# A change to a kernel

A Trainium2 kernel in raw Bass. Each change is traced through the code before it is run; then its result is given, and at the end why.

## The inputs

From the reference program:

~~~python
D_MODEL = 1024
BATCH = 1
SEQ = 2048
DEPTH = 1
DEC_BATCH = 1
DEC_SEQ = 64
PAST_LEN = 128
CHUNK = 64
MIX_WIDTH = D_MODEL
ATTN_WIDTH = MIX_WIDTH // 2
POOL_WIDTH = MIX_WIDTH - ATTN_WIDTH
HEAD_DIM = 64
N_HEADS = ATTN_WIDTH // HEAD_DIM
POOL_WINDOWS = (2, 4, 8, 16)
N_POOL_GROUPS = len(POOL_WINDOWS)
POOL_GROUP = POOL_WIDTH // N_POOL_GROUPS
POOL_HIST = max(POOL_WINDOWS) - 1
Q_BLOCK = 128
EPS = 1e-6
IN_COLS = 4 * ATTN_WIDTH + N_HEADS + 2 * POOL_WIDTH
kernel_name = "fox_pool_hybrid_stream_step"
_drawn_inputs = setup_inputs
def setup_inputs(seed: int = 0) -> dict:
    key = jax.random.key(seed)
    ks = jax.random.split(key, 20)
    f32 = jnp.float32
    D = D_MODEL
    nrm = lambda k, s: jax.random.normal(k, s, f32)
    return {
        "x_prompt": nrm(ks[0], (BATCH, SEQ, D)),
        "x_sample": nrm(ks[1], (DEC_BATCH, DEC_SEQ, D)),
        "c_prompt": nrm(ks[2], (BATCH, D)),
        "c_sample": nrm(ks[3], (DEC_BATCH, D)),
        "cache_k": nrm(ks[4], (DEPTH, DEC_BATCH, PAST_LEN, N_HEADS, HEAD_DIM)),
        "cache_v": nrm(ks[5], (DEPTH, DEC_BATCH, PAST_LEN, N_HEADS, HEAD_DIM)),
        "cache_logf": jax.nn.log_sigmoid(nrm(ks[6], (DEPTH, DEC_BATCH, PAST_LEN, N_HEADS)) + 2.0),
        "state_pool": nrm(ks[7], (DEPTH, DEC_BATCH, POOL_HIST, POOL_WIDTH)),
        "norm_g": 1.0 + 0.05 * nrm(ks[8], (DEPTH, D)),
        "w_ada": 0.3 * D ** -0.5 * nrm(ks[9], (DEPTH, D, 3 * D)),
        "b_ada": 0.02 * nrm(ks[10], (DEPTH, 3 * D)),
        "w_in": D ** -0.5 * nrm(ks[11], (DEPTH, D, IN_COLS)),
        "b_f": 0.1 * nrm(ks[12], (DEPTH, N_HEADS)),
        "w_pool": POOL_GROUP ** -0.5 * nrm(ks[13], (DEPTH, N_POOL_GROUPS, POOL_GROUP, POOL_GROUP)),
        "pool_scale": 1.0 + 0.1 * nrm(ks[14], (DEPTH, POOL_WIDTH)),
        "w_out": MIX_WIDTH ** -0.5 * nrm(ks[15], (DEPTH, MIX_WIDTH, D)),
        "final_g": 1.0 + 0.05 * nrm(ks[16], (D,)),
    }
def setup_inputs(seed=0):
    import zlib
    import numpy as np
    out = dict(_drawn_inputs(seed))
    spreads = {}
    factors = {'cache_k': 8.0, 'cache_v': 8.0, 'cache_logf': 8.0, 'state_pool': 8.0, 'pool_scale': 7.873}
    for name, (base, spread) in spreads.items():
        noise = np.random.default_rng([zlib.crc32(name.encode()), seed]).standard_normal(out[name].shape)
        drawn = base * np.exp(spread * noise) if base else spread * noise
        out[name] = __import__('jax').numpy.asarray(drawn.astype(out[name].dtype))
    for name, factor in factors.items():
        out[name] = (out[name] * factor).astype(out[name].dtype)
    return out
~~~

## The kernel

This version passes the check below. Parts that the changes do not touch are left out, as marked.

~~~python
from contextlib import ExitStack
import concourse.bass as bass
from concourse import mybir
F32 = mybir.dt.float32
F32R = mybir.dt.float32r
BF16 = mybir.dt.bfloat16
ALU = mybir.AluOpType
ACT = mybir.ActivationFunctionType
AX = mybir.AxisListType.X
P = 128
D = 1024
KT = D // P
SEQ = 2048
DEC = 64
PAST = 128
HEADS = 8
DH = 64
PAIRS = HEADS // 2
GROUPS = 4
WINDOWS = (2, 4, 8, 16)
HIST = 15
A = 512
T = SEQ + DEC
TC = T + PAST
NQ = SEQ // P
EPS = 1e-6
SCALE = 1.0 / 8.0
MASKED = -1e30
CHUNKS = [(0, 512), (512, 512), (1024, 512), (1536, 288), (1824, 288)]
NCH = len(CHUNKS)
COL_Q, COL_K, COL_V, COL_AG, COL_F = 0, A, 2 * A, 3 * A, 4 * A
COL_U = COL_F + HEADS
COL_PG = COL_U + A
ROW_CP, ROW_CS, ROW_G, ROW_B, ROW_PS, NROWS = 0, 8, 16, 24, 48, 52
class Scope(ExitStack):
    def __init__(self, nc, tag):
        super().__init__()
        self.nc, self.tag = nc, tag
    def sb(self, name, shape, dt=F32):
        return self.enter_context(self.nc.sbuf_tensor(f"{self.tag}_{name}", shape, dt))
    def ps(self, name, shape, dt=F32):
        return self.enter_context(self.nc.psum_tensor(f"{self.tag}_{name}", shape, dt))
    def sem(self, name):
        return self.enter_context(self.nc.semaphore(f"{self.tag}_{name}"))
def raw(x):
    return x.bitcast(F32)
class Tile:
    def __init__(self, n, kind, g):
        self.n, self.kind, self.g = n, kind, g
        base = {"K": COL_K, "Q": COL_Q, "U": COL_U, "PG": COL_PG, "AG": COL_AG}[kind]
        self.col = base + g * P
        self.split = kind in ("K", "Q")
class Chunk:
    def __init__(self, i, tile, c):
        self.i, self.tile, self.c = i, tile, c
        self.c0, self.n = CHUNKS[c]
class Use:
    def __init__(self, j, slots):
        self.j, self.slot, self.turn = j, j % slots, j // slots
TILE_ORDER = ([("K", 0), ("Q", 0)] + [(kind, g) for g in range(GROUPS) for kind in ("U", "PG")]
              + [(kind, g) for g in range(1, PAIRS) for kind in ("Q", "K")] + [("AG", g) for g in range(PAIRS)])
TILES = [Tile(n, kind, g) for n, (kind, g) in enumerate(TILE_ORDER)]
TILE_CHUNKS = [Chunk(NCH * t.n + c, t, c) for t in TILES for c in range(NCH)]
NT = NQ + 1
PARTS = [(p * 512, 512) for p in range(4)] + [(SEQ, DEC)]
NP = len(PARTS)
U_DEC = HIST + SEQ
U_ALL = U_DEC + HIST + DEC
ACC_RING, M_RING, F_RING, ROW_RING, HL_RING, D_RING = 5, 3, 2, 2, 2, 2
# ... lines 70 to 96 left out
PROJECT_EVENTS = project_events()
def uses(kinds, slots):
    found = [(kind, x) for kind, x in PROJECT_EVENTS if kinds(kind, x)]
    return {(kind, x.i if isinstance(x, Chunk) else x): Use(j, slots) for j, (kind, x) in enumerate(found)}
def chunk_in(kinds):
    return lambda kind, x: kind == "chunk" and x.tile.kind in kinds
M_USES = uses(lambda kind, x: kind in ("cache", "state", "f_sum", "f_turn", "k_rows", "mix", "tails"), M_RING)
F_EV = {}
# ... lines 105 to 110 left out
F_USES = {key: Use(j, F_RING) for key, j in F_EV.items()}
HL_EV = {}
# ... lines 113 to 119 left out
HL_USES = {key: Use(j, HL_RING) for key, j in HL_EV.items()}
ROW_EV = {}
# ... lines 122 to 124 left out
ROW_USES = {key: Use(j, ROW_RING) for key, j in ROW_EV.items()}
SPLIT_CHUNKS = [ch.i for ch in TILE_CHUNKS if ch.tile.split]
PLAIN_CHUNKS = [ch.i for ch in TILE_CHUNKS if not ch.tile.split]
K_CHUNKS = [ch.i for ch in TILE_CHUNKS if ch.tile.kind == "K"]
def stage_project(nc, io, keep, dram):
    ODD = [1.0 / n for n in (15, 13, 11, 9, 7, 5, 3)]
    NM = NT * HEADS
    VC = A + HEADS
    HALF = A // 2
    V_HALF = ((0, HALF + HEADS), (HALF + HEADS, VC))
    GATE_AT = 3
    with Scope(nc, "prj") as s:
        with Scope(nc, "ini") as a:
            ah = a.sb("ah", [P, KT, T])
            al = a.sb("al", [P, KT, T])
# ... lines 140 to 143 left out
        one_b = s.sb("one_b", [P, KT])
# ... lines 145 to 151 left out
        one = s.sb("one", [P, P])
# ... lines 153 to 209 left out
         d_step, d_ok, z_hi, z_lo, fill) = (s.sem(f"t_{n}") for n in names)
        of_out = [s.sem(f"of_out{n}") for n in range(F_RING)]
        row_out = [s.sem(f"row_out{n}") for n in range(ROW_RING)]
        hl_out = [s.sem(f"hl_out{n}") for n in range(HL_RING)]
        cols, ident = keep["cols"], keep["ident"]
        rows = ah[0:NROWS, KT - 1, 528:528 + P]
        slab = al[:, :, 0:2 * D]
        graw = ah[:, :, D:2 * D]
        vraw = ah[:, :, 0:VC]
        mrow = al[0:2, 0, 0:2 * D]
        grow = ah[0:2, 0, D:2 * D]
        gate_b = al[0:2, 1, D:2 * D]
        pair = sc[:, :].rearrange("p (w k) -> p k w", w=2)
        win = io["w_in"][0].rearrange("(k p) n -> p k n", p=P)
        wada = io["w_ada"][0].rearrange("(k p) n -> p k n", p=P)
        GATE_SLOT = (GATE_AT + 2) % 2
        ITEMS = NT + 1
        block = s.enter_context(nc.Block())
        def rows_of(t):
            return DEC if t == NQ else P
        def token_rows(name, t):
            return io[f"{name}_prompt"][0, 0, t * P:(t + 1) * P] if t < NQ else io[f"{name}_sample"][0, 0]
        def turn_slot(t):
            return t % 2 if t < GATE_AT + 2 else (t + 1) % 2
        def v_slot(t):
            return (t + 1) % 2
        def v_uses(t):
            return (t + 1) // 2
        def split_slots(t, even):
            v = vs[:, v_slot(t), :, :].rearrange("p (a g e) c -> p a g e c", a=2, e=2)
            return (v[:, :, :, 0, 0:DH], v[:, :, :, 1, DH:P]) if even else (v[:, :, :, 0, DH:P], v[:, :, :, 1, 0:DH])
        def heads(x):
            v = x.rearrange("p a (g e d) -> p a g e d", e=2, d=DH)
            return v[:, :, :, 0, :], v[:, :, :, 1, :]
        def v_full_of(t):
            return vf[:, v_slot(t), :].rearrange("p (a c) -> p a c", a=2)
        def u_pieces(c0, n):
            prompt = min(n, max(0, SEQ - c0))
            pieces = [(HIST + c0, 0, prompt)] if prompt else []
            return pieces + ([(U_DEC + HIST + c0 + prompt - SEQ, prompt, n - prompt)] if prompt < n else [])
        def k_blocks(ch):
            end = min(ch.n, SEQ - ch.c0)
            blocks = [(o, min(P, end - o)) for o in range(0, end, P)]
            return blocks + ([(end, ch.n - end)] if end < ch.n else [])
        def k_groups(ch):
            blocks = k_blocks(ch)
            whole = sum(1 for o, n in blocks if n == P)
            return [(0, P, whole)] + [(b, n, 1) for b, (o, n) in enumerate(blocks) if n < P]
        def k_dst(ch, b, n, count):
            off, _ = k_blocks(ch)[b]
            tok, ch_cols = ch.c0 + off, slice(ch.tile.g * 2, ch.tile.g * 2 + 2)
            if tok >= SEQ:
                return io["k_sample"][0, 0, tok - SEQ:tok - SEQ + n, ch_cols, :].rearrange("(b q) h d -> q b (h d)", b=1)
            return io["k_prompt"][0, 0, tok:tok + n * count, ch_cols, :].rearrange("(b q) h d -> q b (h d)", b=count)
        def row_dmas(key):
            kind, x = key
            return {"k_rows": len(k_groups(TILE_CHUNKS[x])) if kind == "k_rows" else 0, "z": 0, "tails": 1}[kind]
        def row_free(key):
            use = ROW_USES[key]
            return 16 * sum(row_dmas(k) for k, v in ROW_USES.items() if v.slot == use.slot and v.j < use.j)
        def row_z(key):
            before = [k for k, v in ROW_USES.items() if v.j == ROW_USES[key].j - ROW_RING and k[0] == "z"]
            return before[0][1][0] * NP + before[0][1][1] + 1 if before else 0
        def of_ags(use):
            return 16 * sum(1 for k, v in F_USES.items() if v.slot == use.slot and v.j < use.j
                            and k not in ("cache", "state") and TILE_CHUNKS[k].tile.kind == "AG")
        def of_before(use):
            return next((k for k, v in F_USES.items() if v.j == use.j - F_RING), None)
        def m_wait(eng, sem, key, ahead):
            eng.wait_ge(sem, M_USES[key].j + ahead)
        def store_v(sp, t):
            n, b = rows_of(t), v_slot(t)
            sp.wait_ge(vf_ok, t + 1)
            sp.dma_start(token_rows("v", t).rearrange("s h d -> s (h d)"), vf[0:n, b, :]).then_inc(v_out[b], 16)
            sp.wait_ge(vlo_ok, t + 2)
            sp.dma_start(dram["v"][t, 0:n, :], raw(vs[0:n, b, :, :]).rearrange("p h c -> p (h c)")).then_inc(vs_out[b], 16)
        def load_weights(sp, n):
            if n >= 1:
                sp.wait_ge(wt_lo, n)
            else:
                sp.wait_ge(xn_ok, NT)
            sp.dma_start(wraw[:, :, :], win[:, :, TILES[n].col:TILES[n].col + P]).then_inc(wt_in, 16)
        def store_chunk(sp, ch):
            t, cs = ch.tile, slice(ch.c0, ch.c0 + ch.n)
            if t.split:
                use = HL_USES[ch.i]
                name = "k" if t.kind == "K" else "q"
                sp.wait_ge(free_d, SPLIT_CHUNKS.index(ch.i) + 1)
                sp.dma_start(dram[name][t.g, 0, :, cs], raw(ohi[use.slot][:, 0:ch.n])).then_inc(hl_out[use.slot], 16)
                sp.dma_start(dram[name][t.g, 1, :, cs], raw(olo[use.slot][:, 0:ch.n])).then_inc(hl_out[use.slot], 16)
            elif t.kind == "AG":
                use = F_USES[ch.i]
                sp.wait_ge(free_a, PLAIN_CHUNKS.index(ch.i) + 1)
                sp.dma_start(dram["ag"][t.g, :, cs], of[use.slot][:, 0:ch.n]).then_inc(of_out[use.slot], 16)
        @block.sync
        def _(sp):
            small = [("c_prompt", ROW_CP, KT), ("c_sample", ROW_CS, KT), ("norm_g", ROW_G, KT),
                     ("b_ada", ROW_B, 24), ("pool_scale", ROW_PS, GROUPS)]
            for name, r, n in small:
                sp.dma_start(rows[r:r + n, :], io[name].rearrange("a (k p) -> (a k) p", p=P)).then_inc(rows_in, 16)
            for k in range(KT):
                sp.dma_start(slab[:, k, :], wada[:, k, 0:2 * D]).then_inc(ada_in[k], 16)
            for n, k in enumerate((slice(0, 4), slice(4, 8))):
                sp.dma_start(vraw[:, k, 0:HALF], win[:, k, COL_V:COL_V + HALF]).then_inc(vw_in[n], 16)
                sp.dma_start(vraw[:, k, HALF:HALF + HEADS], win[:, k, COL_F:COL_F + HEADS]).then_inc(vw_in[n], 16)
                sp.dma_start(vraw[:, k, HALF + HEADS:VC], win[:, k, COL_V + HALF:COL_V + A]).then_inc(vw_in[n], 16)
            sp.dma_start(vf[:, v_slot(-1), :], io["cache_v"][0, 0].rearrange("s h d -> s (h d)")).then_inc(cv_in, 16)
            sp.dma_start(bfb[:, :], io["b_f"][0].partition_broadcast(P)).then_inc(small_in, 16)
            sp.dma_start(pastf[:, :], io["cache_logf"][0, 0]).then_inc(small_in, 16)
            for k in range(0, KT, 2):
                sp.dma_start(graw[:, k:k + 2, :], wada[:, k:k + 2, 2 * D:]).then_inc(g_in, 16)
            sp.wait_ge(m_full, 1)
            sp.dma_start(gate_b, io["b_ada"][:, 2 * D:].partition_broadcast(2)).then_inc(gb_in, 16)
            b = v_slot(-1)
            sp.wait_ge(vlo_ok, 1)
            sp.dma_start(dram["v"][NT, :, :], raw(vs[:, b, :, :]).rearrange("p h c -> p (h c)")).then_inc(vs_out[b], 16)
            for t in range(NT):
                if t == GATE_AT:
                    sp.wait_ge(g_ok, 2)
                    sp.dma_start(dram["gate"][:, :], grow).then_inc(g_out, 16)
                if t == NT - 2:
                    load_weights(sp, 0)
                store_v(sp, t)
            sp.wait_ge(v_full, NT)
            sp.dma_start(of[F_USES["cache"].slot][:, :], io["cache_k"][0, 0].rearrange("s h d -> s (h d)")).then_inc(ck_in, 16)
            sp.dma_start(of[F_USES["state"].slot][0:HIST, :], io["state_pool"][0, 0]).then_inc(sp_in, 16)
            for kind, x in PROJECT_EVENTS:
                if kind == "weights":
                    load_weights(sp, x)
# ... lines 339 to 341 left out
                elif kind == "state":
# ... lines 343 to 350 left out
                    sp.dma_start(sa[:, 0:GROUPS * P].rearrange("p (g c) -> p g c", g=GROUPS),
                                 io["w_pool"][0].rearrange("g c d -> c g d")).then_inc(wp_in, 16)
                elif kind == "f_turn":
                    sp.wait_ge(f_ok, 1)
                    sp.dma_start(io["logf_prompt"][0, 0].rearrange("(t p) h -> p t h", p=P), lf[:, 0:NQ, :]).then_inc(f_out, 16)
                    sp.dma_start(io["logf_sample"][0, 0], lf[0:DEC, NQ, :]).then_inc(f_out, 16)
                    sp.wait_ge(f_part, 5)
                    m_wait(sp, m_free, ("f_turn", 0), 1)
                    hi, (lo, nhi, nlo) = raw(fhi[:, :, :]), (fr[:, i, :, :] for i in range(3))
                    for r, (q, k) in enumerate(((hi, None), (None, nhi), (lo, None), (None, nlo))):
                        for name, x in (("fq", q), ("fk", k)):
                            src = one[:, :] if x is None else x[:, 0, :]
                            sp.dma_start(dram[f"{name}p"][r].rearrange("h (t p) -> (h t) p", p=P), src).then_inc(f_out, 16)
                            src = one[0:HEADS, 0:DEC] if x is None else x[0:HEADS, 1, 0:DEC]
                            sp.dma_start(dram[f"{name}d"][r, :, 0:DEC], src).then_inc(f_out, 16)
                        src = one[0:HEADS, :] if k is None else k[HEADS:2 * HEADS, 1, :]
                        sp.dma_start(dram["fkd"][r, :, DEC:DEC + PAST], src).then_inc(f_out, 16)
                elif kind == "k_rows":
                    use = ROW_USES["k_rows", x.i]
# ... lines 370 to 373 left out
                elif kind == "z":
                    use, (g, p) = HL_USES[x], x
                    p0, w = PARTS[p]
                    sp.wait_ge(z_lo, g * NP + p + 1)
                    for part, src in enumerate((ohi, olo)):
                        sp.dma_start(dram["z"][part, PAIRS + g, :, p0:p0 + w], raw(src[use.slot][:, 0:w])).then_inc(hl_out[use.slot], 16)
                elif kind == "tails":
                    use = ROW_USES["tails", x]
                    m_wait(sp, m_free, ("tails", x), 1)
                    dst = io["pool_prompt"][0, 0] if x == 0 else io["pool_sample"][0, 0]
                    sp.dma_start(dst, row[use.slot][0:HIST, :]).then_inc(row_out[use.slot], 16)
            store_chunk(sp, TILE_CHUNKS[-1])
            sp.wait_ge(g_out, 16)
            sp.wait_ge(f_out, 16 * 22)
            for n in range(2):
                sp.wait_ge(hl_out[n], 32 * sum(1 for v in HL_USES.values() if v.slot == n))
                sp.wait_ge(of_out[n], 16 * sum(1 for k, v in F_USES.items() if v.slot == n and k not in ("cache", "state")
                                               and TILE_CHUNKS[k].tile.kind == "AG"))
                sp.wait_ge(row_out[n], 16 * sum(row_dmas(k) for k, v in ROW_USES.items() if v.slot == n))
        @block.gpsimd
        def _(pool):
            pool.memset(ident[:, :], 0.0).then_inc(const, 1)
            pool.memset(keep["mask"][:, :], 0.0).then_inc(const, 1)
            pool.memset(one[:, :], 1.0).then_inc(const, 1)
            pool.wait_ge(const, 3)
# ... lines 399 to 404 left out
            pool.wait_ge(const, 6)
            pool.tensor_copy(keep["identb"][:, :], ident[:, :]).then_inc(const, 1)
            pool.memset(fx[:, :, :], 0.0).then_inc(fill, 1)
            for g, w in enumerate(WINDOWS):
# ... lines 409 to 418 left out
                                   ALU.subtract).then_inc(wt_lo, 1)
        @block.tensor
        def _(pe):
            def turn(t):
                n, b = rows_of(t), turn_slot(t)
                pe.wait_ge(xn_ok, t + 1)
                if t == GATE_AT + 2:
                    pe.wait_ge(hf_ok, KT * t)
                elif t == GATE_AT + 3:
                    pe.wait_ge(g_ok, 2)
                elif t >= 2:
                    pe.wait_ge(hf_ok, KT * (t - 1))
                for k in range(KT):
                    mm = pe.transpose(xps[b][:, k * P:k * P + n], xn[0:n, t % 2, k * P:(k + 1) * P], ident[0:n, 0:n])
                mm.then_inc(xturn, 1)
            def gate():
                pe.wait_ge(g_in, 64)
                pe.wait_ge(hf_ok, KT * (GATE_AT + 1))
                for n in range(2):
                    for k in range(KT):
                        mm = pe.matmul(xps[GATE_SLOT][0:2, n * 512:(n + 1) * 512], pair[:, k, :], graw[:, k, n * 512:(n + 1) * 512],
                                       start=(k == 0), stop=(k == KT - 1))
                mm.then_inc(g_full, 1)
            def value(t):
                n = rows_of(t)
                pe.wait_ge(lo_ok, t + 1)
                if t >= 2:
                    pe.wait_ge(vlo_ok, t)
                ts = slice(t * P, t * P + n)
                for k in range(KT):
                    if t == 0:
                        pe.wait_ge(w_lo, k + 1)
                    for h, w in ((hhi, vhi_w), (hhi, vlo_w), (hlo, vhi_w)):
                        for half, (a0, a1) in enumerate(V_HALF):
                            mm = pe.matmul(vps[t % 2][0:n, half, 0:a1 - a0], h[:, k, ts], w[:, k, a0:a1],
                                           start=(k == 0 and h is hhi and w is vhi_w), stop=(k == KT - 1 and h is hlo))
                mm.then_inc(v_full, 1)
            pe.wait_ge(rows_in, 80)
            pe.wait_ge(const, 4)
            pe.transpose(ada[0][:, 0:NROWS], rows[:, :], ident[0:NROWS, 0:NROWS]).then_inc(turned, 1)
            pe.wait_ge(silu_ok, 1)
            for k in range(KT):
                pe.wait_ge(ada_in[k], 16)
                for n in range(4):
                    mm = pe.matmul(ada[n][0:2, :], pair[:, k, :], slab[:, k, n * 512:(n + 1) * 512],
                                   start=(k == 0), stop=(k == KT - 1))
            mm.then_inc(m_full, 1)
            turn(0)
            pe.wait_ge(m_row, 4)
            for n in range(2 * KT):
                mm = pe.transpose(ada[0][:, 2 * n:2 * n + 2], mrow[:, n * P:(n + 1) * P], ident[0:2, 0:2])
            mm.then_inc(m_col, 1)
            turn(1)
            for t in range(NT):
                if t == GATE_AT:
                    gate()
                if t + 2 < NT:
                    turn(t + 2)
                value(t)
            for kind, x in PROJECT_EVENTS:
# ... lines 479 to 512 left out
                elif kind == "f_sum":
                    pe.wait_ge(f_ok, 2)
                    NF = NQ * HEADS
# ... lines 516 to 520 left out
                elif kind == "f_turn":
                    m_wait(pe, m_free, ("f_sum", 0), 1)
                    pe.transpose(bank[:, 0:P], fs[:, 0:P], ident[:, :])
                    pe.transpose(bank[0:2 * HEADS, P:2 * P], fs[:, P:P + 2 * HEADS], ident[:, :]).then_inc(m_done, 1)
                elif kind == "k_rows":
                    pe.wait_ge(kf_ok, K_CHUNKS.index(x.i) + 1)
# ... lines 527 to 544 left out
        def _(act):
            def load_x(t):
                if t >= NT:
                    return
                n = rows_of(t)
                if t >= 2:
                    act.wait_ge(xn_ok, t - 1)
                src = io["x_prompt"][0, t * P:(t + 1) * P, :] if t < NQ else io["x_sample"][0]
                act.dma_start(xt[0:n, t % 2, :], src).then_inc(x_in[t % 2], 16)
            def square(t):
                n = rows_of(t)
                act.wait_ge(x_in[t % 2], 16 * (t // 2 + 1))
                if t >= 1:
                    act.wait_ge(sq, t)
                act.activation(junk[0:n, :], xt[0:n, t % 2, :], ACT.Square, accum_out=st[0:n, 0, t:t + 1]).then_inc(sq, 1)
            def root(t):
                n = rows_of(t)
                act.wait_ge(var, 2 * t + 2)
                act.activation(st[0:n, 3, t:t + 1], st[0:n, 2, t:t + 1], ACT.Sqrt).then_inc(rs, 1)
            def norm(t):
                n = rows_of(t)
                if t >= 2:
                    act.wait_ge(xturn, t - 1)
                act.wait_ge(nr, 3 * t + 3)
                act.activation(xn[0:n, t % 2, :], xt[0:n, t % 2, :], ACT.Copy, scale=st[0:n, 5, t:t + 1]).then_inc(xn_ok, 1)
                load_x(t + 2)
            def high(t):
                n = rows_of(t)
                act.wait_ge(hf_ok, KT * (t + 1))
                if t == KT:
                    act.wait_ge(g_out, 16)
                act.activation(hhi[:, :, t * P:t * P + n], hf[:, t % 2, :].rearrange("p (k c) -> p k c", k=KT)[:, :, 0:n],
                               ACT.Copy).then_inc(hi_ok, 1)
            def values(t):
                n, b = rows_of(t), v_slot(t)
                if t >= 0:
                    src = vps[t % 2][0:n, :, 0:HALF]
                    act.wait_ge(v_full, t + 1)
                    if t >= 1:
                        act.wait_ge(v_out[b], 16 * (v_uses(t) - (b == 0)))
                    act.activation(v_full_of(t)[0:n], src, ACT.Copy).then_inc(vf_ok, 1)
                else:
                    act.wait_ge(cv_in, 16)
                    src = v_full_of(t)
                if t >= 1:
                    act.wait_ge(vs_out[b], 16 * v_uses(t))
                for d, x in zip(split_slots(t, True), heads(src)):
                    last = act.activation(d[0:n], x, ACT.Copy)
                last.then_inc(vhi_ok, 1)
            def weights(n):
                act.wait_ge(wt_in, 16 * (n + 1))
                if n >= 2:
                    act.wait_ge(full, NCH * (n - 1))
                act.activation(whi[n % 2][:, :, :], wraw[:, :, :], ACT.Copy).then_inc(wt_hi, 1)
            load_x(0)
            load_x(1)
            act.wait_ge(cols_ok, 1)
            act.activation(sc[:, :], cols[:, ROW_CP:ROW_CP + 2 * KT], ACT.Silu).then_inc(silu_ok, 1)
            for t in range(2):
                square(t)
                root(t)
                norm(t)
            square(2)
            root(2)
            for k in range(KT):
                if k % 4 == 0:
                    act.wait_ge(vw_in[k // 4], 48)
                act.activation(vhi_w[:, k, :], vraw[:, k, :], ACT.Copy).then_inc(w_hi, 1)
            act.wait_ge(m_full, 1)
            for n in range(2):
                act.activation(mrow[:, n * 512:(n + 1) * 512], ada[n][0:2, :], ACT.Copy).then_inc(m_row, 1)
            norm(2)
            square(3)
            root(3)
            high(0)
            values(-1)
            for t in range(NT):
                if t + 3 < NT:
                    norm(t + 3)
                if t + 1 < NT:
# ... lines 625 to 631 left out
            act.wait_ge(f_step, 3)
            act.activation(lx[:, 1, :], lx[:, 0, :], ACT.Exp, scale=-1.0).then_inc(f_exp, 1)
            mixed = 0
            for kind, x in PROJECT_EVENTS:
                if kind == "weights":
                    weights(x)
                elif kind == "chunk":
# ... lines 639 to 649 left out
                    if t.kind == "K":
                        act.activation(of[use.slot][:, 0:x.n], src, ACT.Copy).then_inc(kf_ok, 1)
                    elif t.kind == "AG":
                        act.activation(of[use.slot][:, 0:x.n], src, ACT.Silu).then_inc(free_a, 1)
# ... lines 654 to 665 left out
                    if t.split:
                        use = HL_USES[x.i]
                        if use.turn:
                            act.wait_ge(hl_out[use.slot], 32 * use.turn)
                        act.activation(ohi[use.slot][:, 0:x.n], src, ACT.Copy, scale=SCALE if t.kind == "Q" else 1.0).then_inc(split_hi, 1)
                elif kind == "cache":
                    use = HL_USES["cache"]
                    m_wait(act, m_done, ("cache", 0), 1)
                    if use.turn:
                        act.wait_ge(hl_out[use.slot], 32 * use.turn)
                    act.activation(ohi[use.slot][:, :], mps[M_USES["cache", 0].slot][:, :], ACT.Copy).then_inc(z_hi, 1)
                elif kind == "f_turn":
                    m_wait(act, m_done, ("f_turn", 0), 1)
                    act.wait_ge(v_out[0], 16 * (NT // 2))
                    bank = mps[M_USES["f_turn", 0].slot]
                    act.activation(fhi[:, 0, :], bank[:, 0:P], ACT.Copy).then_inc(f_hi, 1)
                    act.activation(fhi[0:2 * HEADS, 1, :], bank[0:2 * HEADS, P:2 * P], ACT.Copy).then_inc(f_hi, 1)
                elif kind == "z":
                    use, w = HL_USES[x], PARTS[x[1]][1]
                    m_wait(act, m_free, ("mix", x), 1)
                    act.wait_ge(hl_out[use.slot], 32 * use.turn)
                    act.activation(ohi[use.slot][:, 0:w], row[ROW_USES["z", x].slot][:, 0:w], ACT.Copy).then_inc(z_hi, 1)
        @block.vector
        def _(dve):
            def stats(t):
                n = rows_of(t)
                r = [st[0:n, i, t:t + 1] for i in range(6)]
                dve.wait_ge(sq, t + 1)
                dve.tensor_scalar(r[1], r[0], 1.0 / D, EPS, ALU.mult, ALU.add).then_inc(var, 1)
                dve.wait_ge(var, 2 * t + 1)
                dve.reciprocal(r[2], r[1]).then_inc(var, 1)
                dve.wait_ge(rs, t + 1)
                dve.tensor_scalar(r[4], r[3], r[3], r[1], ALU.mult, ALU.mult).then_inc(nr, 1)
                dve.wait_ge(nr, 3 * t + 1)
                dve.tensor_scalar(r[5], r[4], -0.5, 1.5, ALU.mult, ALU.add).then_inc(nr, 1)
                dve.wait_ge(nr, 3 * t + 2)
                dve.tensor_scalar(r[5], r[5], r[3], None, ALU.mult).then_inc(nr, 1)
            def modulate(t):
                n = rows_of(t)
                which = 0 if t < NQ else 1
                dve.wait_ge(xturn, t + 1)
                if t >= 2:
                    dve.wait_ge(lo_ok, t - 1)
                src = xps[turn_slot(t)]
                for k in range(KT):
                    dve.tensor_scalar(hf[:, t % 2, k * P:k * P + n], src[:, k * P:k * P + n],
                                      keep["scale"][:, k, which:which + 1], keep["shift"][:, k, which:which + 1],
                                      ALU.mult, ALU.add).then_inc(hf_ok, 1)
            def lows(t):
                n = rows_of(t)
                src = vps[t % 2][0:n, :, 0:HALF] if t >= 0 else v_full_of(t)
                dve.wait_ge(vhi_ok, t + 2)
                if t >= 0:
                    last = dve.tensor_tensor(fx[0:n, :, t], vps[t % 2][0:n, 0, HALF:HALF + HEADS], bfb[0:n, :], ALU.add)
                if t == NT - 1:
                    last.then_inc(f_step, 1)
                for d, x, hi in zip(split_slots(t, False), heads(src), split_slots(t, True)):
                    last = dve.tensor_tensor(d[0:n], x, raw(hi[0:n]), ALU.subtract)
                last.then_inc(vlo_ok, 1)
# ... lines 725 to 727 left out
                def step(ins):
                    d_count[0] += 1
                    ins.then_inc(d_step, 1)
                    dve.wait_ge(d_step, d_count[0])
# ... lines 732 to 761 left out
            dve.wait_ge(turned, 1)
            dve.tensor_copy(cols[:, :], ada[0][:, 0:NROWS]).then_inc(cols_ok, 1)
            dve.wait_ge(cols_ok, 1)
            dve.tensor_scalar(one_b[:, :], cols[:, ROW_B + KT:ROW_B + 2 * KT], 1.0, None, ALU.add).then_inc(ab, 1)
            stats(0)
            stats(1)
            stats(2)
            for k in range(KT):
                dve.wait_ge(w_hi, k + 1)
                dve.tensor_tensor(vlo_w[:, k, :], vraw[:, k, :], raw(vhi_w[:, k, :]), ALU.subtract).then_inc(w_lo, 1)
            dve.wait_ge(m_full, 1)
            for n in range(2, 4):
                dve.tensor_copy(mrow[:, n * 512:(n + 1) * 512], ada[n][0:2, :]).then_inc(m_row, 1)
            dve.wait_ge(ab, 1)
            dve.wait_ge(m_col, 1)
            cps = ada[0][:, 0:4 * KT].rearrange("p (a k w) -> p a k w", a=2, w=2)
            wide = [P, KT, 2]
            dve.tensor_tensor(keep["shift"][:, :, :], cps[:, 0], cols[:, ROW_B:ROW_B + KT].unsqueeze(2).broadcast_to(wide),
                              ALU.add).then_inc(ab, 1)
            dve.tensor_tensor(keep["scale"][:, :, :], cps[:, 1], one_b[:, :].unsqueeze(2).broadcast_to(wide), ALU.add).then_inc(ab, 1)
            dve.wait_ge(ab, 3)
            dve.tensor_tensor(keep["scale"][:, :, :], keep["scale"][:, :, :],
                              cols[:, ROW_G:ROW_G + KT].unsqueeze(2).broadcast_to(wide), ALU.mult).then_inc(ab, 1)
            dve.wait_ge(ab, 4)
            modulate(0)
            stats(3)
            modulate(1)
            lows(-1)
            dve.wait_ge(small_in, 32)
            dve.tensor_copy(lf[:, NT, :], pastf[:, :]).then_inc(f_ok, 1)
            for t in range(NT):
                if t == GATE_AT:
                    dve.wait_ge(g_full, 1)
                    dve.wait_ge(gb_in, 16)
                    for n in range(2):
                        cs = slice(n * 512, (n + 1) * 512)
                        dve.tensor_tensor(grow[:, cs], xps[GATE_SLOT][0:2, cs], gate_b[:, cs], ALU.add).then_inc(g_ok, 1)
                if t + 4 < NT:
                    stats(t + 4)
                if t + 2 < NT:
                    modulate(t + 2)
                lows(t)
            x = fx[:, :, :].rearrange("p h t -> p (h t)")
            ax, e, sq_, q, mn = (lx[:, i, :] for i in range(5))
            count = 1
            def step(ins):
                nonlocal count
                count += 1
                ins.then_inc(f_step, 1)
                dve.wait_ge(f_step, count)
# ... lines 812 to 905 left out
    def __init__(self, index, head, groups):
        self.index, self.head, self.groups = index, head, groups
        self.rows = slice(4 * groups[0], 4 * groups[-1] + 4)
        self.pair, self.e = divmod(head, 2)
        self.blocks, self.pieces, self.units, self.outs = [], [], [], []
class Block:
    def __init__(self, step, row, m, q0, w0, k0, n, b, mask0, last):
        self.step, self.row, self.m, self.q0 = step, row, m, q0
        self.w0, self.k0, self.n, self.b = w0, k0, n, b
        self.mask0, self.last = mask0, last
class Piece:
    def __init__(self, step, c, row, m, part, w0, n):
        self.step, self.c, self.row, self.m, self.part, self.w0, self.n = step, c, row, m, part, w0, n
class Unit:
    def __init__(self, step, out, c, tile, w0, keys, q0, width, skip):
        self.step, self.out, self.c, self.tile, self.w0, self.keys = step, out, c, tile, w0, keys
        self.q0, self.width, self.skip, self.n = q0, width, skip, width - skip
        self.dec = tile >= NQ
        self.first = self.last = False
class Out:
    def __init__(self, step, q0, width):
        self.step, self.q0, self.width, self.cols = step, q0, width, slice(q0, q0 + width)
NR = NQ + 1
PIECE = 1024
STEP_GROUPS = ((0, 1), (2,), (3,))
NG = len(STEP_GROUPS)
STEPS = [Step(NG * h + n, h, groups) for h in range(HEADS) for n, groups in enumerate(STEP_GROUPS)]
BLOCKS, PIECES, UNITS, OUTS = [], [], [], []
def put(table, own, item):
    item.i = len(table)
    table.append(item)
    own.append(item)
    return item
def key_tiles(c):
    whole, edge = list(range(4 * c)), list(range(4 * c, 4 * c + 4))
    return {0: edge, 1: [0] + edge + [1, 2, 3], 2: [0, 1, 2, 3] + edge + [4, 5, 6, 7],
            3: whole[0:8] + edge + whole[8:12]}[c]
def plan(st):
    for c in st.groups:
        for row in range(4 * c + 3, 4 * c - 1, -1):
# ... lines 946 to 970 left out
    def __init__(self, k):
        self.i = k
W_OUT = [Slice(k) for k in range(KT)]
S_RING, T_RING, W_RING, O_RING = 3, 3, 6, 2
LAST_PIECE = {u.i: max(p.i for p in u.step.pieces if p.c == u.c and (p.row == NQ) == u.dec and p.w0 <= u.w0) for u in UNITS}
ROW_END = {(b.step.index, b.row): b.i for b in BLOCKS if b.last}
NEVER = 1 << 40
class Plan:
    PRIORITY = {"PE": ("turn", "score", "value"), "ACT": ("out", "high", "exp", "w_high"), "DVE": ("low", "add", "score", "den", "w_low")}
    def __init__(self):
        self.end, self.next = {}, {}
        self.free = {"PE": 0, "ACT": 0, "DVE": 0}
        self.order = {"PE": [], "ACT": [], "DVE": []}
        self.short = False
        self.tables = {"turn": UNITS, "value": UNITS, "high": UNITS, "low": UNITS, "out": OUTS, "add": OUTS, "exp": PIECES, "den": STEPS,
                       "w_high": W_OUT, "w_low": W_OUT}
    def at(self, what, i):
        return self.end.get((what, i), NEVER) if i >= 0 else 0
    def arrived(self, x, c):
        return 6000 * c if x.step.head == 0 else 0
    def ready(self, engine, kind, x):
        at = self.at
# ... lines 993 to 1052 left out
ORDER = Plan().run()
def stage_finish(nc, io, keep, dram):
    KQ = DH + 4
    NB, NU, NO = len(BLOCKS), len(UNITS), len(OUTS)
    with Scope(nc, "att") as s:
# ... lines 1058 to 1071 left out
            gate = a.sb("gate", [P, 2, D])
            st_ = a.sb("st", [P, 6, NT])
        vt = [s.sb(f"vt{e}", [P, NQ + 2, P], F32R) for e in range(2)]
        SIZES = (4 * 512 + 4 * 1024 + DEC + PAST, 4 * 1536, 4 * SEQ)
        ARENA = SIZES[0] + SIZES[2]
# ... lines 1077 to 1108 left out
        QK, V = 16 * 10, 16 * 3
        NS, NRD = 5, NG + 1
# ... lines 1111 to 1119 left out
        W = [P] * NQ + [DEC]
        wv = io["w_out"][0].rearrange("(k p) n -> p k n", p=P)
        LAST = NS * (PAIRS - 1)
        FIRST_ROWS = [next(b.i for b in BLOCKS if b.row // 4 == c) for c in range(4)]
        FIRST_UNITS = [next(u.i for u in UNITS if u.c == c) for c in range(4)]
        block = s.enter_context(nc.Block())
        def halves(e):
            return (slice(0, DH), slice(DH, P)) if e == 0 else (slice(DH, P), slice(0, DH))
        def weights(st, row, w0, n):
            at = {0: 512 * row, 1: 4 * 512 + (row % 4) * 1024, 2: (row % 4) * 1536, 3: (row % 4) * 2048, 4: 4 * 512 + 4 * 1024}[row // 4]
            at += ARENA - SIZES[st.index % NG] if st.index % 2 else 0
            return wts[0:DEC if row == NQ else P, at + w0:at + w0 + n]
        def rows_done(st):
            return sum(sum(b.last for b in x.blocks) for x in STEPS[:st.index + 1])
        def gates(out):
            return NS * out.step.pair + out.i % NS
        def load_qk(sp, h):
            pair, e = divmod(h, 2)
            lo, hi = e * DH, (e + 1) * DH
            q, k = dram["q"], dram["k"]
            for dst, src in ((qa[e][0:DH, :], q[pair, 0, lo:hi, :]), (qa[e][DH:P, :], q[pair, 1, lo:hi, :]),
                             (ka[e][0:DH, :], k[pair, 0, lo:hi, :]), (ka[e][DH:P, :], k[pair, 0, lo:hi, :]),
                             (qb[e][0:DH, :], q[pair, 0, lo:hi, :]), (kb[e][0:DH, :], k[pair, 1, lo:hi, :]),
                             (qb[e][DH:KQ, 0:SEQ], dram["fqp"][:, h, :]), (qb[e][DH:KQ, SEQ:T], dram["fqd"][:, h, :]),
                             (kb[e][DH:KQ, 0:SEQ], dram["fkp"][:, h, :]), (kb[e][DH:KQ, SEQ:TC], dram["fkd"][:, h, :])):
                sp.dma_start(raw(dst), src).then_inc(qk_in[e], 16)
        def load_v(sp, h):
            e = h % 2
            v = dram["v"][:, :, bass.ts(h, P)]
            sp.dma_start(raw(vt[e][0:DEC, :, :]), v[:, 0:DEC].rearrange("t p c -> p t c")).then_inc(v_in[e], 16)
            for a, b in ((0, NQ), (NQ + 1, NQ + 2)):
                sp.dma_start(raw(vt[e][DEC:P, a:b, :]), v[a:b, DEC:P].rearrange("t p c -> p t c")).then_inc(v_in[e], 16)
        def load_first(eng, c, half):
            q, k = dram["q"][0], dram["k"][0]
            spans = [(512 * c, 512 * c + 512, 512 * c + 512)] + ([(SEQ, T, TC)] if c == 0 else [])
            for a, bq, bk in spans:
                fq, fk = (dram["fqp"][:, 0, a:bq], dram["fkp"][:, 0, a:bk]) if a < SEQ else (dram["fqd"][:, 0, :], dram["fkd"][:, 0, :])
                parts = (((qa[0][0:DH, a:bq], q[0, 0:DH, a:bq]), (qa[0][DH:P, a:bq], q[1, 0:DH, a:bq]),
                          (qb[0][0:DH, a:bq], q[0, 0:DH, a:bq]), (qb[0][DH:KQ, a:bq], fq)),
                         ((ka[0][0:DH, a:bk], k[0, 0:DH, a:bk]), (ka[0][DH:P, a:bk], k[0, 0:DH, a:bk]),
                          (kb[0][0:DH, a:bk], k[1, 0:DH, a:bk]), (kb[0][DH:KQ, a:bk], fk)))
                for dst, src in parts[half]:
                    eng.dma_start(raw(dst), src).then_inc(q0_in[c], 16)
        def load_first_v(eng, c):
            v = dram["v"][:, :, 0:P]
            eng.dma_start(raw(vt[0][:, 4 * c:4 * c + 4, :]), v[4 * c:4 * c + 4].rearrange("t p c -> p t c")).then_inc(v0_in[c], 16)
            if c == 0:
                eng.dma_start(raw(vt[0][0:DEC, NQ, :]), v[NQ, 0:DEC]).then_inc(v0_in[c], 16)
                eng.dma_start(raw(vt[0][:, NQ + 1, :]), v[NQ + 1]).then_inc(v0_in[c], 16)
        def recs(st):
            return 16 * sum(len(x.groups) + (0 in x.groups) - (1 in x.groups) for x in STEPS[:st.index + 1] if x.e == st.e)
        def rec_out(sp, st):
            sp.wait_ge(rec_ok, st.index + 1)
            h, e, r = st.head, st.e, st.rows
            sp.dma_start(dram["rden"][h, P * r.start:P * r.stop].rearrange("(t p) -> p t", p=P),
                         rec[:, e, r], allow_slow_non_contiguous=True).then_inc(rd_out[e], 16)
            if 0 in st.groups:
                sp.dma_start(dram["rden"][h, SEQ:T].rearrange("(p t) -> p t", t=1), rec[0:DEC, e, NQ:NR]).then_inc(rd_out[e], 16)
        def gate_in(sp, st):
            sp.wait_ge(rd_out[0], 16 * NRD * (st.pair + 1))
            sp.wait_ge(rd_out[1], recs(st))
            for out in st.outs:
                n = gates(out)
                if n >= 2:
                    sp.wait_ge(g_lo, n - 1)
                sp.dma_start(ag[n % 2][:, 0:out.width], dram["ag"][st.pair, :, out.cols]).then_inc(rb_in[n % 2], 16)
                for e in range(2):
                    sp.dma_start(rb[n % 2][halves(e)[0], 0:out.width],
# ... lines 1188 to 1190 left out
        def gate_out(sp, n):
            out = [x for x in OUTS if x.step.e == 1][n]
            sp.wait_ge(g_lo, n + 1)
            for part, z in enumerate((zhi, zlo)):
                sp.dma_start(dram["z"][part, out.step.pair, :, out.cols], raw(z[n % 2][:, 0:out.width])).then_inc(z_out[n % 2], 16)
        def z_gate(t):
            order = [out.q0 for out in OUTS if out.step.pair == PAIRS - 1 and out.step.e == 1]
            return LAST + order.index(SEQ if t == NQ else 512 * (t // 4))
        def load_token(sp, t):
            b, n, c0, g = t % 2, W[t], t * P, z_gate(t)
            if t >= 2:
                sp.wait_ge(full1, t - 1)
            sp.wait_ge(z_out[g % 2], 32 * (g // 2 + 1))
            for part, (z, z_pair) in enumerate(((zh, 0), (zl, 1))):
                sp.dma_start(raw(z[b][:, :, 0:n]), dram["z"][z_pair, :, :, c0:c0 + n].rearrange("k p c -> p k c")).then_inc(z_in[b], 16)
            if t >= 2:
                sp.wait_ge(yr, 2 * (t - 1))
            sp.dma_start(xr[0:n, b, :], io["x_prompt"][0, c0:c0 + n, :] if t < NQ else io["x_sample"][0]).then_inc(x_in[b], 16)
# ... lines 1209 to 1458 left out
_IN = ["x_prompt", "x_sample", "c_prompt", "c_sample", "cache_k", "cache_v", "cache_logf", "state_pool",
       "norm_g", "w_ada", "b_ada", "w_in", "b_f", "w_pool", "pool_scale", "w_out", "final_g"]
_OUT = [("y_prompt", (1, SEQ, D)), ("y_sample", (1, DEC, D)),
# ... lines 1462 to 1465 left out
_SCRATCH = {"v": [NQ + 2, P, HEADS * P], "k": [PAIRS, 2, P, TC], "q": [PAIRS, 2, P, T], "ag": [PAIRS, P, T],
            "fqp": [4, HEADS, SEQ], "fqd": [4, HEADS, DEC], "fkp": [4, HEADS, SEQ], "fkd": [4, HEADS, DEC + PAST],
            "gate": [2, D], "z": [2, KT, P, T], "rden": [HEADS, T]}
def build(nc, io):
    dram = {n: nc.dram_tensor(f"scratch_{n}", s, F32, kind="Internal").ap() for n, s in _SCRATCH.items()}
    with Scope(nc, "keep") as s:
        keep = {
            "ident": s.sb("ident", [P, P]), "identb": s.sb("identb", [P, P], BF16), "mask": s.sb("mask", [P, P], BF16),
            "cols": s.sb("cols", [P, NROWS]),
            "shift": s.sb("shift", [P, KT, 2]), "scale": s.sb("scale", [P, KT, 2]),
        }
        stage_project(nc, io, keep, dram)
        stage_finish(nc, io, keep, dram)
def kernel(**inputs):
# ... lines 1480 to 1483 left out
    arrays, io = {}, {}
    for name in _IN:
        a = np.ascontiguousarray(inputs[name])
        arrays[f"in_{name}"] = a
        io[name] = nc.dram_tensor(f"in_{name}", a.shape, mybir.dt.from_np(a.dtype), kind="ExternalInput").ap()
    for name, shape in _OUT:
        io[name] = nc.dram_tensor(f"out_{name}", shape, F32, kind="ExternalOutput").ap()
# ... lines 1491 to 1494 left out
~~~

## The check

Each version is built for the chip and then run in the instruction-level simulator with its race detector on. The run must end, and the outputs must be finite and agree with the reference within bounds. A version can fail by a data race, a semaphore race, a deadlock, NaN or inf, wrong values, a read of memory that it has not written, or a refusal by the build. The simulator fills memory that was never written with NaN and refuses most reads of bytes that still belong to an earlier tile.

## Change 1, to the kernel above

~~~diff
--- before.py
+++ after.py
@@ -216,9 +216,10 @@
         slab = al[:, :, 0:2 * D]
         graw = ah[:, :, D:2 * D]
         vraw = ah[:, :, 0:VC]
-        mrow = al[0:2, 0, 0:2 * D]
-        grow = ah[0:2, 0, D:2 * D]
-        gate_b = al[0:2, 1, D:2 * D]
+        QUAD = [slice(32 * n, 32 * n + 2) for n in range(4)]
+        mrow = [al[QUAD[n], 0, n * 512:(n + 1) * 512] for n in range(4)]
+        grow = [ah[QUAD[n], 0, D + n * 256:D + (n + 1) * 256] for n in range(4)]
+        gate_b = [al[QUAD[n], 1, D + n * 256:D + (n + 1) * 256] for n in range(4)]
         pair = sc[:, :].rearrange("p (w k) -> p k w", w=2)
         win = io["w_in"][0].rearrange("(k p) n -> p k n", p=P)
         wada = io["w_ada"][0].rearrange("(k p) n -> p k n", p=P)
@@ -319,14 +320,17 @@
             for k in range(0, KT, 2):
                 sp.dma_start(graw[:, k:k + 2, :], wada[:, k:k + 2, 2 * D:]).then_inc(g_in, 16)
             sp.wait_ge(m_full, 1)
-            sp.dma_start(gate_b, io["b_ada"][:, 2 * D:].partition_broadcast(2)).then_inc(gb_in, 16)
+            for n in range(4):
+                bias = io["b_ada"][:, 2 * D + n * 256:2 * D + (n + 1) * 256]
+                sp.dma_start(gate_b[n], bias.partition_broadcast(2)).then_inc(gb_in, 16)
             b = v_slot(-1)
             sp.wait_ge(vlo_ok, 1)
             sp.dma_start(dram["v"][NT, :, :], raw(vs[:, b, :, :]).rearrange("p h c -> p (h c)")).then_inc(vs_out[b], 16)
             for t in range(NT):
                 if t == GATE_AT:
-                    sp.wait_ge(g_ok, 2)
-                    sp.dma_start(dram["gate"][:, :], grow).then_inc(g_out, 16)
+                    for n in range(4):
+                        sp.wait_ge(g_ok, n + 1)
+                        sp.dma_start(dram["gate"][:, n * 256:(n + 1) * 256], grow[n]).then_inc(g_out, 16)
                 if t == NT - 2:
                     load_weights(sp, 0)
                 store_v(sp, t)
@@ -383,7 +387,7 @@
                     dst = io["pool_prompt"][0, 0] if x == 0 else io["pool_sample"][0, 0]
                     sp.dma_start(dst, row[use.slot][0:HIST, :]).then_inc(row_out[use.slot], 16)
             store_chunk(sp, TILE_CHUNKS[-1])
-            sp.wait_ge(g_out, 16)
+            sp.wait_ge(g_out, 64)
             sp.wait_ge(f_out, 16 * 22)
             for n in range(2):
                 sp.wait_ge(hl_out[n], 32 * sum(1 for v in HL_USES.values() if v.slot == n))
@@ -425,7 +429,7 @@
                 if t == GATE_AT + 2:
                     pe.wait_ge(hf_ok, KT * t)
                 elif t == GATE_AT + 3:
-                    pe.wait_ge(g_ok, 2)
+                    pe.wait_ge(g_ok, 4)
                 elif t >= 2:
                     pe.wait_ge(hf_ok, KT * (t - 1))
                 for k in range(KT):
@@ -434,9 +438,10 @@
             def gate():
                 pe.wait_ge(g_in, 64)
                 pe.wait_ge(hf_ok, KT * (GATE_AT + 1))
-                for n in range(2):
-                    for k in range(KT):
-                        mm = pe.matmul(xps[GATE_SLOT][0:2, n * 512:(n + 1) * 512], pair[:, k, :], graw[:, k, n * 512:(n + 1) * 512],
+                for k in range(KT):
+                    for n in range(4):
+                        cs = slice(n * 256, (n + 1) * 256)
+                        mm = pe.matmul(xps[GATE_SLOT][QUAD[n], cs], pair[:, k, :], graw[:, k, cs],
                                        start=(k == 0), stop=(k == KT - 1))
                 mm.then_inc(g_full, 1)
             def value(t):
@@ -460,13 +465,14 @@
             for k in range(KT):
                 pe.wait_ge(ada_in[k], 16)
                 for n in range(4):
-                    mm = pe.matmul(ada[n][0:2, :], pair[:, k, :], slab[:, k, n * 512:(n + 1) * 512],
+                    mm = pe.matmul(ada[n][QUAD[n], :], pair[:, k, :], slab[:, k, n * 512:(n + 1) * 512],
                                    start=(k == 0), stop=(k == KT - 1))
             mm.then_inc(m_full, 1)
             turn(0)
             pe.wait_ge(m_row, 4)
             for n in range(2 * KT):
-                mm = pe.transpose(ada[0][:, 2 * n:2 * n + 2], mrow[:, n * P:(n + 1) * P], ident[0:2, 0:2])
+                q = n // 4
+                mm = pe.transpose(ada[q][:, n % 4 * 2:n % 4 * 2 + 2], mrow[q][:, n % 4 * P:(n % 4 + 1) * P], ident[QUAD[q], QUAD[q]])
             mm.then_inc(m_col, 1)
             turn(1)
             for t in range(NT):
@@ -572,7 +578,7 @@
                 n = rows_of(t)
                 act.wait_ge(hf_ok, KT * (t + 1))
                 if t == KT:
-                    act.wait_ge(g_out, 16)
+                    act.wait_ge(g_out, 64)
                 act.activation(hhi[:, :, t * P:t * P + n], hf[:, t % 2, :].rearrange("p (k c) -> p k c", k=KT)[:, :, 0:n],
                                ACT.Copy).then_inc(hi_ok, 1)
             def values(t):
@@ -612,7 +618,7 @@
                 act.activation(vhi_w[:, k, :], vraw[:, k, :], ACT.Copy).then_inc(w_hi, 1)
             act.wait_ge(m_full, 1)
             for n in range(2):
-                act.activation(mrow[:, n * 512:(n + 1) * 512], ada[n][0:2, :], ACT.Copy).then_inc(m_row, 1)
+                act.activation(mrow[n], ada[n][QUAD[n], :], ACT.Copy).then_inc(m_row, 1)
             norm(2)
             square(3)
             root(3)
@@ -771,18 +777,19 @@
                 dve.tensor_tensor(vlo_w[:, k, :], vraw[:, k, :], raw(vhi_w[:, k, :]), ALU.subtract).then_inc(w_lo, 1)
             dve.wait_ge(m_full, 1)
             for n in range(2, 4):
-                dve.tensor_copy(mrow[:, n * 512:(n + 1) * 512], ada[n][0:2, :]).then_inc(m_row, 1)
+                dve.tensor_copy(mrow[n], ada[n][QUAD[n], :]).then_inc(m_row, 1)
             dve.wait_ge(ab, 1)
             dve.wait_ge(m_col, 1)
-            cps = ada[0][:, 0:4 * KT].rearrange("p (a k w) -> p a k w", a=2, w=2)
             wide = [P, KT, 2]
-            dve.tensor_tensor(keep["shift"][:, :, :], cps[:, 0], cols[:, ROW_B:ROW_B + KT].unsqueeze(2).broadcast_to(wide),
-                              ALU.add).then_inc(ab, 1)
-            dve.tensor_tensor(keep["scale"][:, :, :], cps[:, 1], one_b[:, :].unsqueeze(2).broadcast_to(wide), ALU.add).then_inc(ab, 1)
-            dve.wait_ge(ab, 3)
+            for n, (dst, bias) in enumerate(((keep["scale"], one_b[:, :]), (keep["shift"], cols[:, ROW_B:ROW_B + KT]))):
+                for q in range(2):
+                    ks = slice(4 * q, 4 * q + 4)
+                    dve.tensor_tensor(dst[:, ks, :], ada[2 - 2 * n + q][:, 0:KT].rearrange("p (k w) -> p k w", w=2),
+                                      bias[:, ks].unsqueeze(2).broadcast_to([P, 4, 2]), ALU.add).then_inc(ab, 1)
+            dve.wait_ge(ab, 5)
             dve.tensor_tensor(keep["scale"][:, :, :], keep["scale"][:, :, :],
                               cols[:, ROW_G:ROW_G + KT].unsqueeze(2).broadcast_to(wide), ALU.mult).then_inc(ab, 1)
-            dve.wait_ge(ab, 4)
+            dve.wait_ge(ab, 6)
             modulate(0)
             stats(3)
             modulate(1)
@@ -792,10 +799,9 @@
             for t in range(NT):
                 if t == GATE_AT:
                     dve.wait_ge(g_full, 1)
-                    dve.wait_ge(gb_in, 16)
-                    for n in range(2):
-                        cs = slice(n * 512, (n + 1) * 512)
-                        dve.tensor_tensor(grow[:, cs], xps[GATE_SLOT][0:2, cs], gate_b[:, cs], ALU.add).then_inc(g_ok, 1)
+                    dve.wait_ge(gb_in, 64)
+                    for n in range(4):
+                        dve.tensor_tensor(grow[n], xps[GATE_SLOT][QUAD[n], n * 256:(n + 1) * 256], gate_b[n], ALU.add).then_inc(g_ok, 1)
                 if t + 4 < NT:
                     stats(t + 4)
                 if t + 2 < NT:
~~~

### Trace

1. The hunks in order:
 - Views: `QUAD[n]` is partitions 32n..32n+1. `mrow`, `grow` and `gate_b` become lists of four views on `al` and `ah`.
 - SP: four bias loads on `gb_in`, four gate stores on `g_out`, final wait `g_out` 64.
 - PE `turn(6)`: waits `g_ok` 4.
 - PE `gate()`: loops swapped, four 256-column outputs, one per quadrant of `xps[1]`.
 - PE ada matmuls: output `ada[n][QUAD[n], :]`. The 16 transposes go to `ada[0..3]` with identity `ident[QUAD[q], QUAD[q]]`.
 - ACT: `high(8)` waits `g_out` 64, and the `mrow` copies change.
 - DVE: `mrow` copies, shift/scale from four banks, `ab` 5 and 6, `gb_in` 64, four gate adds.

2. Views. `mrow[0]` is al[0:2, 0, 0:512] and `mrow[3]` is al[96:98, 0, 1536:2048]. `gate_b[3]` is al[96:98, 1, 1792:2048]. `grow[3]` is ah[96:98, 0, 1792:2048]. All stay in the row and column ranges of the old views; only the partitions differ. `mrow` (k=0) and `gate_b` (k=1) do not overlap.

3. Does a new partition clobber slab data still needed? `slab` covers all 128 partitions, so the old partitions 0:2 held slab data as well. ACT, DVE and SP each wait `m_full` 1 before writing. That increment sits on the last of 32 ada matmuls, k=7 n=3, which is now in column tile 96 while earlier ones are in tiles 0, 32 and 64. The Trainium skill, in its TensorE page, states that matmuls start and complete in program order even across tiles, so one increment on the last is sound. Closed.

4. Ada matmul legality. Stationary `pair[:, k, :]` is [128, 2], moving is [128, 512], and the output is 2 partitions at 0, 32, 64 or 96, one bank each. The same page allows column tiles with output start at those four partitions. Each `ada[n]` is a separate tensor written with 512 fp32, a full bank, so `start` at k=0 clears only its own group.

5. Copies. ACT reads `ada[0]` partitions 0:2 and `ada[1]` 32:34; DVE reads `ada[2]` 64:66 and `ada[3]` 96:98. Sources and destinations are [2, 512], start in the same quadrant and fall in different banks per engine. `m_row` gets 2 + 2 = 4, which PE awaits.

6. Transposes. n=0: q=0, input mrow[0][:, 0:128], output ada[0][:, 0:2]. n=6: q=1, input mrow[1][:, 256:384], output ada[1][:, 4:6]. n=15: q=3, input mrow[3][:, 384:512], output ada[3][:, 6:8]. Input and identity both start at partition 32q, and `ident[32q:32q+2, 32q:32q+2]` is a diagonal block, hence a 2×2 identity. PE already waited `const` 4, and the whole of `ident` is used for other transposes.

7. Can two row tiles hit one bank at once? K=2 at partition 32q means row tile q. Outputs of tile q go only to `ada[q]`, so different row tiles never share a bank. The following `turn(1)` writes `xps[1]`. The preceding readers of `ada` are finished by `m_row` 4. `ada[0]`'s earlier use for `rows` was read before `cols_ok`, which precedes `silu_ok`, which PE awaited. Closed.

8. Shift and scale mapping. The old columns 0..1023 gave shift and 1024..2047 scale. New n=0, dst scale: `ada[2 - 0 + q]` is ada[2], ada[3], holding columns 1024..2047. New n=1, dst shift: ada[0], ada[1]. For q=1, ks is 4:8, and k-tile 4+j sits in columns 2j:2j+2 with w as the inner dimension, matching `(k w)` with 8 columns. Output [P, 4, 2], bias broadcast [P, 4, 2]. The biases are `one_b` for scale and `ROW_B` for shift, as before. PSUM supplies one input only.

9. `ab` counts: one_b gives 1, four adds give 5, and the multiply waits 5 and gives 6; `modulate(0)` waits 6. The multiply reads all of `scale`, written by two adds, both covered by 5. `wide` is still defined and `cps` has no printed later use.

10. Is a later tensor on the `ada` banks, such as `vps`, exposed? The allocation lines are left out. `value(0)` waits `lo_ok` 1, whose producer depends on `hf` of tile 0, written by `modulate(0)` after `ab` 6. By then all four banks have been read. Closed for either layout.

11. Gate matmuls. `gate()` waits `g_in` 64 and `hf_ok` 32, so `modulate(3)`, the last reader of xps[1], is finished. Outputs: n=0 partitions 0:2 columns 0:256, n=1 partitions 32:34 columns 256:512, both in the first bank; n=2 and n=3 at 64 and 96 in the second bank. With k outermost, two groups are open in one bank. Does n=1's `start` wipe n=0's bits? The PSUM page of the Trainium skill gives the zero region as bank × written quadrants and calls groups in different quadrants independent. M=2 writes one quadrant each, so at k=1 n=0 still accumulates. Column tiles may share a bank, and all use row position 0 with K=128. Closed by the quadrant rule.

12. Gate adds. DVE waits `g_full` 1 and `gb_in` 64, the total of four DMAs, so no partial count can satisfy it. For each n, `grow[n]`, the `xps` slice and `gate_b[n]` are [2, 256] starting at 32n. There is one SBUF tensor input and one PSUM input, so the different-quadrant case does not arise. `grow` overwrites graw k=0, which all gate matmuls have read by `g_full`.

13. Stores. SP waits `g_ok` 1, 2, 3, 4 before each DMA of `dram["gate"][:, n*256:(n+1)*256]`; the four pieces cover 1024 columns. DVE increments in order at t=3. `g_out` reaches 64, and `high(8)` and the final wait both ask for the full 64. `grow` sits at columns 1024 and up, first overwritten by `high(8)` if `hhi` shares `ah`; the wait of 64 covers all pieces.

14. Does anything overwrite `gate_b` early? If `hlo` lies over `al`, tile 8 is the first to reach column 1024. Tile 8 needs `turn(8)`, which PE issues after `turn(6)` passed `g_ok` 4. That orders all four adds first even if a left-out wait still names a smaller count. `mrow` lies where tile 0 would write, after `modulate(0)`, hence after `m_col`.

15. Deadlock check. PE issues `gate()` in its t=3 iteration, before turn(5) and value(3). DVE adds at t=3 depend on `g_full` and on bias loads that SP issued after `m_full`. `turn(6)` comes at PE's t=4, with `g_ok` 4 already reachable. SP's waits at t=3 precede store_v(3), as before. No cycle appears.

16. Bias source: `io["b_ada"][:, 2048+256n : ...]` keeps rank [1, 256] with the same `partition_broadcast(2)` form; n=3 ends at 3072, the last column.

17. Weighing: no fault is found. The riskiest access is the pair of open accumulation groups in one bank of `xps[1]`, closed by `QUAD[n]` placing them in different quadrants. Next is the row-tiled transpose, closed by `ada[q]` giving each row tile its own bank. A builder restriction on partition 96 is the remaining doubt. The forecast is a pass.

Verdict before the run: it passes the check (chance of passing: 88 in 100).

### Result

The version passed the check.

## Why change 1 passed

A near version failed with a data race:

~~~text
PsumBankConflict: PSUM bank conflict (core 0): PE WRITE(ada_acc0) and the earlier PE WRITE(ada_acc0) both use PSUM bank 4, partitions 0-31, and nothing orders them: the earlier instruction is PE instruction #45 and engine PE is only synchronized with PE instructions through #33. PSUM collision: two Tensor Engine matmuls from different row tiles (stationary operands at SBUF partitions 0 and 32, tiling mode 32x128) write the same PSUM bank quadrant (partitions 0-127 and 0-127) without ordering. The PE array runs different row tiles of one tiling mode concurrently; on trn2 this is NRT error 1004 (PSUM_COLLISION) at 4 or more fp32 columns per matmul and silently wrong sums at 1-2 columns.
[cut]
~~~

From that version to this one:

~~~diff
--- before.py
+++ after.py
@@ -473,5 +473,5 @@
             for n in range(2 * KT):
                 q = n // 4
-                mm = pe.transpose(ada[0][:, 2 * n:2 * n + 2], mrow[q][:, n % 4 * P:(n % 4 + 1) * P], ident[QUAD[q], QUAD[q]])
+                mm = pe.transpose(ada[q][:, n % 4 * 2:n % 4 * 2 + 2], mrow[q][:, n % 4 * P:(n % 4 + 1) * P], ident[QUAD[q], QUAD[q]])
             mm.then_inc(m_col, 1)
             turn(1)
@@ -781,13 +781,14 @@
             dve.wait_ge(ab, 1)
             dve.wait_ge(m_col, 1)
-            cps = ada[0][:, 0:4 * KT].rearrange("p (a k w) -> p a k w", a=2, w=2)
             wide = [P, KT, 2]
-            dve.tensor_tensor(keep["shift"][:, :, :], cps[:, 0], cols[:, ROW_B:ROW_B + KT].unsqueeze(2).broadcast_to(wide),
-                              ALU.add).then_inc(ab, 1)
-            dve.tensor_tensor(keep["scale"][:, :, :], cps[:, 1], one_b[:, :].unsqueeze(2).broadcast_to(wide), ALU.add).then_inc(ab, 1)
-            dve.wait_ge(ab, 3)
+            for n, (dst, bias) in enumerate(((keep["scale"], one_b[:, :]), (keep["shift"], cols[:, ROW_B:ROW_B + KT]))):
+                for q in range(2):
+                    ks = slice(4 * q, 4 * q + 4)
+                    dve.tensor_tensor(dst[:, ks, :], ada[2 - 2 * n + q][:, 0:KT].rearrange("p (k w) -> p k w", w=2),
+                                      bias[:, ks].unsqueeze(2).broadcast_to([P, 4, 2]), ALU.add).then_inc(ab, 1)
+            dve.wait_ge(ab, 5)
             dve.tensor_tensor(keep["scale"][:, :, :], keep["scale"][:, :, :],
                               cols[:, ROW_G:ROW_G + KT].unsqueeze(2).broadcast_to(wide), ALU.mult).then_inc(ab, 1)
-            dve.wait_ge(ab, 4)
+            dve.wait_ge(ab, 6)
             modulate(0)
             stats(3)
~~~

The easiest place to break is the block of 16 small transposes. Each `mrow[q]` now starts at partition 32q, and its identity is `ident[QUAD[q], QUAD[q]]`, so the K=2 operands select four different row tiles.

The near version sent all of them to `ada[0][:, 2 * n:2 * n + 2]`. Its message reports two PE writes to `ada_acc0` in bank 4, with stationary operands at partitions 0 and 32 and nothing ordering them. The pair is likely n=3 (q=0) and n=4 (q=1), the first neighbours from different row tiles. Disjoint columns do not help, because the conflict is per bank and quadrant, and each output spans all 128 partitions.

This version writes `ada[q][:, n % 4 * 2:n % 4 * 2 + 2]`, so row tile q meets only its own bank. DVE follows with four adds: scale from `ada[2]` and `ada[3]`, shift from `ada[0]` and `ada[1]`, with `ab` at 5 and then 6.

The deciding rule is in the message and in the Trainium skill's PSUM page: TensorE writes from different row tiles may not use one bank × quadrant at once. The gate matmuls differ. They use K=128, and `QUAD[n]` puts their open groups in separate quadrants, whose bits are independent by that page.

The trace in hindsight. The forecast was right. Step 7 decided it: it named the row tiles and closed them with `ada[q]`, the exact line the near version lacked. Step 11 closed the two groups open in one bank by the quadrant rule.

Step 14 is inexact: "`mrow` lies where tile 0 would write" fits only the first 128 columns. The four views cover columns 0 to 2047, tiles 0 to 15. The ordering after `m_col` still covers them.

Step 10 rested on left-out lines for the producer of `lo_ok` and the bank layout, as did the remarks on where `hhi` and `hlo` lie in steps 13 and 14. The pass settles the doubt about partition 96 in the build and simulator; on a chip it is not run.

To carry over. When operands with K of 32 or less are moved to start partitions 0, 32, 64 and 96, check that unordered matmuls or transposes from different row tiles of one tiling mode write different PSUM banks or different quadrants, since disjoint columns of one bank and quadrant do not separate them.
